# A change to a kernel

A Trainium2 kernel in raw Bass for eight cores. Each change is traced through the code before it is run; then its result is given, and at the end why.

## The inputs

From the reference program:

~~~python
D_MODEL = 1024
BATCH = 1
SEQ = 1024
DEPTH = 1
CHUNK = 64
CONV_DIM = 512
CONV_GROUPS = 8
CONV_WIDTH = 31
N_HEADS = 8
N_KV_HEADS = 2
HEAD_DIM = 64
GQA = N_HEADS // N_KV_HEADS
Q_DIM = N_HEADS * HEAD_DIM
KV_DIM = N_KV_HEADS * HEAD_DIM
MIX_DIM = CONV_DIM + Q_DIM
IN_DIM = 2 * CONV_DIM + Q_DIM + 2 * KV_DIM
WINDOW = 128
WINDOW_CHUNKS = WINDOW // CHUNK
BAND = WINDOW_CHUNKS * CHUNK
D_FF = 2816
N_SUB = 3
RES_WEIGHTS = (0.5, 1.0, 0.5)
EPS = 1e-6
NEG_INF = -1e30
kernel_name = "hymba_conformer_swa_sink_alibi_macaron"
_drawn_inputs = setup_inputs
def setup_inputs(seed: int = 0) -> dict:
    key = jax.random.key(seed)
    ks = jax.random.split(key, 20)
    f32 = jnp.float32
    def nrm(k, shape, fan_in):
        return jax.random.normal(k, shape, f32) * (fan_in ** -0.5)
    return {
        "x": jax.random.normal(ks[0], (BATCH, SEQ, D_MODEL), f32),
        "c": jax.random.normal(ks[1], (BATCH, D_MODEL), f32),
        "ada_w": nrm(ks[2], (DEPTH, D_MODEL, 3 * N_SUB * D_MODEL), D_MODEL),
        "ada_b": 0.01 * jax.random.normal(ks[3], (DEPTH, 3 * N_SUB * D_MODEL), f32),
        "norm_pre": 1.0 + 0.01 * jax.random.normal(ks[4], (DEPTH, N_SUB, D_MODEL), f32),
        "norm_post": 1.0 + 0.01 * jax.random.normal(ks[5], (DEPTH, N_SUB, D_MODEL), f32),
        "ffn1_w_gate": nrm(ks[6], (DEPTH, D_MODEL, D_FF), D_MODEL),
        "ffn1_w_up": nrm(ks[7], (DEPTH, D_MODEL, D_FF), D_MODEL),
        "ffn1_w_down": nrm(ks[8], (DEPTH, D_FF, D_MODEL), D_FF),
        "ffn2_w_gate": nrm(ks[9], (DEPTH, D_MODEL, D_FF), D_MODEL),
        "ffn2_w_up": nrm(ks[10], (DEPTH, D_MODEL, D_FF), D_MODEL),
        "ffn2_w_down": nrm(ks[11], (DEPTH, D_FF, D_MODEL), D_FF),
        "mix_w_in": nrm(ks[12], (DEPTH, D_MODEL, IN_DIM), D_MODEL),
        "conv_w": nrm(ks[13], (DEPTH, CONV_WIDTH, 1, CONV_DIM), CONV_WIDTH),
        "conv_b": 0.01 * jax.random.normal(ks[14], (DEPTH, CONV_DIM), f32),
        "conv_ln_g": 1.0 + 0.01 * jax.random.normal(ks[15], (DEPTH, CONV_DIM), f32),
        "conv_ln_b": 0.01 * jax.random.normal(ks[16], (DEPTH, CONV_DIM), f32),
        "attn_sinks": jax.random.normal(ks[17], (DEPTH, N_HEADS), f32),
        "mix_w_out": nrm(ks[18], (DEPTH, MIX_DIM, D_MODEL), MIX_DIM),
    }
def setup_inputs(seed=0):
    import zlib
    import numpy as np
    out = dict(_drawn_inputs(seed))
    spreads = {}
    factors = {'ada_b': 4.024,
     'norm_pre': 7.872,
     'norm_post': 8.0,
     'conv_b': 64.0,
     'conv_ln_g': 64.0,
     'conv_ln_b': 64.0,
     'attn_sinks': 8.0}
    for name, (base, spread) in spreads.items():
        noise = np.random.default_rng([zlib.crc32(name.encode()), seed]).standard_normal(out[name].shape)
        drawn = base * np.exp(spread * noise) if base else spread * noise
        out[name] = __import__('jax').numpy.asarray(drawn.astype(out[name].dtype))
    for name, factor in factors.items():
        out[name] = (out[name] * factor).astype(out[name].dtype)
    return out
~~~

## The kernel

This version passes the check below. Parts that the changes do not touch are left out, as marked.

~~~python
import numpy as np
import concourse.bass as bass
import concourse.mybir as mybir
from contextlib import ExitStack
from concourse.bass_utils import run_bass_kernel_spmd
F32, F32R = mybir.dt.float32, mybir.dt.float32r
ALU, ACT, AX = mybir.AluOpType, mybir.ActivationFunctionType, mybir.AxisListType
N_CORES = 8
P = 128
SEQ, D = 1024, 1024
KT = D // P
OWN = SEQ // N_CORES
CH = 64
HALO = CH
FF = 2816
NF = FF // P
NU = FF // (2 * P)
CONV, TAPS = 512, 31
CT = CONV // P
NH, HD = 8, 64
EPS = 1e-6
# ... lines 22 to 27 left out
TOK = (HALO + OWN, HALO + OWN, OWN)
# ... lines 29 to 38 left out
DIAGS = 24
ADA = KT // 2
ROW_MODS = {0: (0, 1, 2, 3), 5: (0, 1, 2, 3), 6: (2, 3), 7: (0, 1, 2, 3), 8: (0, 1, 2, 3)}
PAIR = 2 * P
# ... lines 43 to 85 left out
DVE_ADAS = [b for b in STREAM if b[0] == "ada" and b not in PE_ADAS]
HALVED = (("gu", 0), ("gu", 1))
EARLY = ("g2", 1, 0)
def build_program():
# ... lines 90 to 96 stand in the diff
    dn_d = [ext(f"dn{i}", [NF // 2, P, BLK]) for i in range(2)]
    in_d, out_d = ext("w_in", [NT // 2, P, BLK]), ext("w_out", [KT // 2, P, BLK])
    y_d = ext("y", [OWN, D], "ExternalOutput")
    ctx = ExitStack()
    def sb(name, shape, dt=F32):
        return ctx.enter_context(nc.sbuf_tensor(name, shape, dt))
    def sem(name):
        return ctx.enter_context(nc.semaphore(name))
    with ctx:
        raw = sb("raw", [P, RAW, BLK])
        w_hi, w_lo = sb("w_hi", [P, WS, BLK], F32R), sb("w_lo", [P, WS, BLK], F32R)
        h = sb("h", [P, KT * 2 * TOK[0]], F32R)
        act = sb("act", [P, 2 * 4 * P], F32R)
        x_own, x_halo = sb("x_own_sb", [P, D]), sb("x_halo_sb", [P, D])
# ... lines 111 to 116 stand in the diff
        silu_c = sb("silu_c", [P, D])
        silu_pad, tanh_col = sb("silu_pad", [P, KT, 32]), sb("tanh_col", [P, KT])
        silu_col = silu_pad[:, :, 0]
        mod_rows = silu_c[:, :]
        c_row = gate_b[0:1, :]
        gB, uB = sb("gB", [P, TOK[0]]), sb("uB", [P, TOK[0]])
        gs, us = sb("gs", [P, TOK[0]]), sb("us", [P, TOK[0]])
        th, sg, a_f = sb("th", [P, 2 * P]), sb("sg", [P, 2 * P]), sb("a_f", [P, 2 * P])
# ... lines 125 to 130 stand in the diff
        q_buf = hf_buf[:, 0:512].rearrange("p (c g t) -> p c g t", c=2, g=4)
        v_tok = hf_buf[:, 512:768].rearrange("p (c d) -> p c d", c=2)
        k_buf, v_buf = gB, uB
# ... lines 134 to 140 stand in the diff
        amul, gcol = sb("amul", [P, 3, KT]), sb("gcol", [P, 3, KT])
        ssq, root = sb("ssq", [P, 6, 2]), sb("root", [P, 6, 2])
        var, newt = sb("var", [P, 6, 2]), sb("newt", [P, 6, 2])
        half_ssq, mean0 = sb("half_ssq", [P, 3, 2]), sb("mean0", [P, 3])
        eps_col, loaded = sb("eps_col", [P, 1]), sb("loaded", [P, 8])
        sm = sb("sm", [P, 7, NH])
        maskadd = sb("maskadd", [P, 1])
        MX, NEGM, DIFF, SUMS, ES, DEN, RDEN = range(7)
        pgu = ctx.enter_context(nc.psum_tensor("pgu", [P, 4 * 512], F32))
        py = ctx.enter_context(nc.psum_tensor("py", [P, D], F32))
        ph = ctx.enter_context(nc.psum_tensor("ph", [P, D], F32))
        def bank(n):
            return pgu[:, n * 512:(n + 1) * 512]
        def h_view(s):
            return h[:, 0:KT * 2 * TOK[s]].rearrange("p (k c) -> p k c", k=KT)
        T = TOK[0]
        def act1(f):
            return hf_buf[:, (f % 4) * T:(f % 4 + 1) * T]
# ... lines 159 to 168 left out
        first_row = xn[:, 0:2 * PAIR].rearrange("p (i n) -> p i n", i=2)
        mod_bank = (ph, py, py, ph)
        mod_cols = (ph[:, 768:768 + KT], py[:, 512:512 + KT], py[:, 512:512 + KT], ph[:, 768:768 + KT])
        raw_in = [sem(f"raw_in{i}") for i in range(RAW)]
        c_in, cols_in, x_in, xh_in = sem("c_in"), sem("cols_in"), sem("x_in"), sem("xh_in")
        y_out = sem("y_out")
        const_r, dist_r, iota_r, lnh_r = sem("const_r"), sem("dist_r"), sem("iota_r"), sem("lnh_r")
        c_mm, thc_r, silu_r = sem("c_mm"), sem("thc_r"), sem("silu_r")
        thcol_r, silucol_r = sem("thcol_r"), sem("silucol_r")
# ... lines 178 to 184 stand in the diff
        half_r, mean0_r = sem("half_r"), sem("mean0_r")
        gB_r, uB_r, th_r = sem("gB_r"), sem("uB_r"), sem("th_r")
        g_sum, sg_r, u_sum, a_r = sem("g_sum"), sem("sg_r"), sem("u_sum"), sem("a_r")
# ... lines 188 to 194 stand in the diff
        tapd_r, tapp_r, tap_mm = sem("tapd_r"), sem("tapp_r"), sem("tap_mm")
        conv_v, conv_a = sem("conv_v"), sem("conv_a")
        vt_mm, vt_r = sem("vt_mm"), sem("vt_r")
        s_mm, s_r, mx_r, p_r, pn_r = sem("s_mm"), sem("s_r"), sem("mx_r"), sem("p_r"), sem("pn_r")
        pT_mm, pTa_r, pTv_r, o_mm = sem("pT_mm"), sem("pTa_r"), sem("pTv_r"), sem("o_mm")
        o_hi_r, o_lo_r = sem("o_hi_r"), sem("o_lo_r")
        mean_mm, cen_r, sq_r, var_mm = sem("mean_mm"), sem("cen_r"), sem("sq_r"), sem("var_mm")
        lroot_r, yn_r, lth_r, lf_r, c_hi_r, c_lo_r = sem("lroot_r"), sem("yn_r"), sem("lth_r"), sem("lf_r"), sem("c_hi_r"), sem("c_lo_r")
        out_mm, laf_r = sem("out_mm"), sem("laf_r")
        act_self, dve_self, pool_self = sem("act_self"), sem("dve_self"), sem("pool_self")
# ... lines 205 to 218 left out
        def diag_by(n):
            by = POOL_DIAG[:n + 1]
            return (tapp_r, sum(by)) if by[n] else (tapd_r, n + 1 - sum(by))
# ... lines 222 to 227 stand in the diff
        def t_bank(s, jj):
            if s == 0 and jj >= 2:
                return py[:, (jj - 2) * 512:(jj - 1) * 512]
            return bank(jj if s else jj + 2)
# ... lines 232 to 251 left out
        block = ctx.enter_context(nc.Block())
        @block.sync
        def _(sp):
# ... lines 255 to 261 stand in the diff
                if n >= RAW:
                    old = STREAM[n - RAW]
                    if old[0] == "ada":
                        if old in PE_ADAS:
                            sp.wait_ge(row_mm, PE_ADAS.index(old) + 1)
                        else:
                            sp.wait_ge(ada_used, 2 * (DVE_ADAS.index(old) + 1))
                    elif old[:2] == ("dn", 0):
                        sp.wait_ge(*used(old))
                    else:
                        wait_split(sp, old)
                dst, landed, _ = raw_at(b)
                sp.dma_start(dst, sources[b[0]](b)).then_inc(landed, 16)
            for n in range(2):
                d = slice(n * D // 2, (n + 1) * D // 2)
                sp.wait_ge(x1_r, 3 + n)
                sp.dma_start(y_d[:, d], x_own[:, d]).then_inc(y_out, 16)
            sp.wait_ge(y_out, 32)
        @block.gpsimd
        def _(pool):
            one = Chain(pool, pool_self)
# ... lines 283 to 298 left out
            def tap_diags(first, end):
                for n in range(first, end):
# ... lines 301 to 307 left out
                    nc.gpsimd.tensor_scalar(tapd[:, n % DIAGS, :], ident[:, :], tap_of(n), None, ALU.mult).then_inc(tapp_r, 1)
            tap_diags(0, PE_TAPS)
            pool.wait_ge(yn_r, 1)
            for ct in range(CT):
                last = nc.gpsimd.tensor_scalar(ybuf[:, P * ct:P * (ct + 1)], cacc[:, ct, :], lng_col[:, ct:ct + 1],
                                               lnb_col[:, ct:ct + 1], ALU.mult, ALU.add)
            last.then_inc(laf_r, 1)
        @block.scalar
        def _(a):
            one = Chain(a, act_self)
            act_fn = nc.scalar.activation
            def split_hi(b, first=0, end=BLK):
                src, landed, count = raw_at(b)
                a.wait_ge(landed, count)
# ... lines 322 to 332 stand in the diff
                if n >= 2:
                    a.wait_ge(col_mm, n - 1)
                act_fn(first_row[:, n % 2, :], first_at(n)[0], ACT.Copy).then_inc(row_r, 1)
            def group_rows(g):
# ... lines 337 to 341 left out
                width = PAIR * len(GROUPS[g])
                act_fn(mod_rows[:, 0:width], mod_bank[g][:, 0:width], ACT.Copy).then_inc(grp_r, 1)
            def load_table(fn):
                n = next(loads)
                act_fn(loaded[:, n:n + 1], eps_col[:, :], fn)
            def pre_norm(s):
                if s == 0:
                    a.wait_ge(const_r, 1)
# ... lines 350 to 364 stand in the diff
                n, T = 4 * s + jj, TOK[s]
                a.wait_ge(t_mm, n + 1)
                a.wait_ge(mods_r, mods_at(3 * s + 1, 2 * jj))
                if n >= 2:
                    a.wait_ge(h_lo_r, n - 1)
                for i in range(2):
                    j = 2 * jj + i
                    last = act_fn(hf[:, n % 2, i * T:(i + 1) * T], t_bank(s, jj)[:, i * T:(i + 1) * T], ACT.Identity,
                                  bias=modcol[:, 3 * s, j:j + 1], scale=amul[:, s, j:j + 1])
                one(last)
                act_fn(h_view(s)[:, 2 * jj:2 * jj + 2, 0:T],
                       hf[:, n % 2, 0:2 * T].rearrange("p (i t) -> p i t", i=2), ACT.Copy).then_inc(h_hi_r, 1)
            def ffn1():
                for f in range(NF):
# ... lines 379 to 385 left out
                    act_fn(gB[:, :], G[:, T:2 * T], ACT.Copy).then_inc(gB_r, 1)
# ... lines 387 to 389 left out
                    act_fn(th[:, 0:T], gs[:, :], ACT.Tanh, scale=0.5).then_inc(th_r, 1)
# ... lines 391 to 395 left out
                    act_fn(uB[:, :], up[:, T:2 * T], ACT.Copy).then_inc(uB_r, 1)
# ... lines 397 to 399 left out
            def act2_hi(f):
                a.wait_ge(a2_mm, f + 1)
                if f >= 2:
                    a.wait_ge(down_mm, NF // 2 + f - 2)
                act_fn(act2(f)[:, 0:2 * P], bank(2 + f % 2)[:, 0:2 * P], ACT.Copy).then_inc(act2_hi_r, 1)
            def ffn2():
                for f in range(NU):
# ... lines 407 to 416 left out
                    act_fn(th[:, :], bank(f % 2)[:, 0:2 * P], ACT.Tanh, scale=0.5).then_inc(th2_r, 1)
                    if f == GATE2:
                        gate(2)
                load_table(ACT.Sqrt)
                act2_hi(NU - 1)
            def gate(s):
                a.wait_ge(gb_mm, s + 1)
                if s:
# ... lines 425 to 430 stand in the diff
                    act_fn(sbuf_s[:, d], py[:, d], ACT.Square, accum_out=half_ssq[:, s, n:n + 1]).then_inc(half_r, 1)
                a.wait_ge(half_r, 2 * s + 2)
                a.wait_ge(mean0_r, s + 1)
# ... lines 434 to 447 stand in the diff
            first_copy(2)
            h_hi(0, 1)
            h_hi(0, 2)
# ... lines 451 to 464 left out
            def tile(ti):
# ... lines 466 to 469 left out
                own = HALO if kind == "q" else 0
                act_fn(tB[:, ti % 2, own:], bank(ti % 4)[:, T + own:2 * T], ACT.Copy,
                       scale=float(HD) ** -0.5 if kind == "q" else 1.0).then_inc(tB_r, 1)
                if kind == "b":
# ... lines 474 to 476 left out
                    act_fn(th[:, 0:T], gs[:, :], ACT.Tanh, scale=0.5).then_inc(pth_r, 1)
            def tap_diags(first, end):
                for n in range(first, end):
# ... lines 480 to 485 left out
                    act_fn(tapd[:, n % DIAGS, :], ident[:, :], ACT.Copy,
                           scale=tap_of(n)).then_inc(tapd_r, 1)
            done = 0
            for ti in range(GLU):
# ... lines 490 to 495 left out
                done = min(done + 3, DIAGS)
# ... lines 497 to 508 left out
            act_fn(ybuf[:, 0:512], cacc[:, :, :].rearrange("p c t -> p (c t)"), ACT.Square).then_inc(sq_r, 1)
            tile(GLU + 2)
            a.wait_ge(var_mm, 1)
            act_fn(ln_root[:, :], ph[:, 640:768], ACT.Sqrt, bias=eps_col[:, :], scale=1.0 / CONV).then_inc(lroot_r, 1)
# ... lines 513 to 518 left out
            for ct in range(CT):
                last = act_fn(ybuf[:, 512 + P * ct:512 + P * (ct + 1)], cacc[:, ct, :], ACT.Tanh,
                              bias=lnb_col[:, ct:ct + 1], scale=lng_col[:, ct:ct + 1])
            last.then_inc(lth_r, 1)
            a.wait_ge(vt_mm, 1)
            act_fn(v_tok[:, :, :], ph[:, 256:512].rearrange("p (c d) -> p c d", c=2), ACT.Copy).then_inc(vt_r, 1)
            a.wait_ge(lf_r, 1)
            act_fn(mix_c[:, :, 0:OWN], ybuf[:, 512:1024].rearrange("p (c t) -> p c t", c=CT),
                   ACT.Copy).then_inc(c_hi_r, 1)
            split_hi(("g2", 0, 0))
            for kv in range(2):
                heads = slice(4 * kv, 4 * kv + 4)
                a.wait_ge(mx_r, kv + 1)
                for i in range(4 * kv, 4 * kv + 4):
                    act_fn(s_view[:, i, :], s_view[:, i, :], ACT.Exp, bias=sm[:, NEGM, i:i + 1],
                           accum_out=sm[:, SUMS, i:i + 1])
                act_fn(sm[:, ES, heads], sm[:, DIFF, heads], ACT.Exp).then_inc(p_r, 1)
            load_table(ACT.Sqrt)
            a.wait_ge(pT_mm, 1)
            act_fn(pT[:, 0:512], bank(2), ACT.Copy).then_inc(pTa_r, 1)
            a.wait_ge(o_mm, 1)
            act_fn(mix_a[:, :, 0:OWN].rearrange("p g (c t) -> p c g t", c=2),
                   bank(0).rearrange("p (c g t) -> p c g t", c=2, g=4), ACT.Copy).then_inc(o_hi_r, 1)
# ... lines 542 to 550 left out
        def _(dve):
            one = Chain(dve, dve_self)
            TTo, TS, STT = nc.vector.tensor_tensor, nc.vector.tensor_scalar, nc.vector.scalar_tensor_tensor
            def split_lo(b):
                dve.wait_ge(hi_r, split_at(b))
                hi, lo = split_of(b)
                TTo(lo, raw_at(b)[0], hi.bitcast(F32), ALU.subtract).then_inc(lo_r, 1)
            def split_lo_half(b, half):
                at = slice(half * D, (half + 1) * D)
                dve.wait_ge(hi_r, split_at(b) - 1 + half)
                hi, lo = split_of(b)
                TTo(lo[:, at], raw_at(b)[0][:, at], hi[:, at].bitcast(F32), ALU.subtract).then_inc(lo_r, 1)
            def ada(b, r):
                src, landed, count = raw_at(b)
# ... lines 565 to 568 left out
                STT(half, half, 1.0, silu_c[:, :], ALU.mult, ALU.mult,
                    accum_out=modacc[:, m, j:j + 1]).then_inc(ada_used, 1)
# ... lines 571 to 576 left out
            def modulation(m, first, end, group=None):
                s, part, at = m // 3, m % 3, slice(first, end)
# ... lines 579 to 583 left out
                elif m == 0:
                    dve.wait_ge(col_mm, end // 2)
                    sums = first_at(first // 2)[1]
                else:
                    dve.wait_ge(ada_used, 2 * (DVE_ADAS.index(("ada", ADA * m + (end - 1) // 2)) + 1))
# ... lines 589 to 592 left out
                if part == 1:
                    one(ins)
                    ins = STT(amul[:, s, at], modcol[:, m, at], 1.0, of(NPRE + KT * s),
                              ALU.add, ALU.mult)
                if part == 2:
                    one(ins)
                    ins = STT(gcol[:, s, at], modcol[:, m, at], RES[s], of(NPOST + KT * s), ALU.mult, ALU.mult)
                ins.then_inc(mods_r, 1)
            def gate_diag(s):
                dve.wait_ge(mods_r, mods_at(3 * s + 2))
                for j in range(KT):
                    last = TS(gate_buf[s][:, j * P:(j + 1) * P], ident[:, :], gcol[:, s, j:j + 1], None, ALU.mult)
# ... lines 605 to 614 stand in the diff
                def middle(self):
                    dve.wait_ge(dve_self, self.at)
                    self.at = one.mark(STT(self.t, self.y, self.v, self.y, ALU.mult, ALU.mult))
                def end(self):
                    dve.wait_ge(dve_self, self.at)
                    self.at = one.mark(STT(self.y, self.t, 3.0, self.y, ALU.subtract, ALU.mult))
                def ready(self):
                    dve.wait_ge(dve_self, self.at)
                def all(self):
                    self.middle()
                    self.end()
                    self.ready()
            def first_norms():
                dve.wait_ge(ssq_r, 1)
                own = InverseNorm(r_x, 0, 0)
                dve.wait_ge(ssqh_r, 1)
                halo = InverseNorm(r_x, 0, 1)
# ... lines 632 to 641 stand in the diff
                dve.wait_ge(t_mm, n + 1)
                dve.wait_ge(mods_r, mods_at(3 * s + 1, 2 * jj))
                if n >= 2:
                    dve.wait_ge(h_lo_r, n - 1)
                for i in range(2):
                    j = 2 * jj + i
                    last = TS(hf[:, n % 2, i * T:(i + 1) * T], t_bank(s, jj)[:, i * T:(i + 1) * T],
                              amul[:, s, j:j + 1], modcol[:, 3 * s, j:j + 1], ALU.mult, ALU.add)
                one(last)
                input_at[n] = one.mark(nc.vector.tensor_copy(
                    h_view(s)[:, 2 * jj:2 * jj + 2, 0:T], hf[:, n % 2, 0:2 * T].rearrange("p (i t) -> p i t", i=2)))
            def h_lo(s, jj):
                n, T = 4 * s + jj, TOK[s]
                if INPUT_BY[s][jj] == "V":
                    dve.wait_ge(dve_self, input_at[n])
# ... lines 657 to 659 left out
                TTo(hv[:, :, T:2 * T], hf[:, n % 2, 0:2 * T].rearrange("p (i t) -> p i t", i=2),
                    hv[:, :, 0:T].bitcast(F32), ALU.subtract).then_inc(h_lo_r, 1)
# ... lines 662 to 666 left out
            def ffn1():
                late = []
                for f in range(NF):
# ... lines 670 to 672 left out
                    TTo(gs[:, :], G[:, 0:T], gB[:, :], ALU.add).then_inc(g_sum, 1)
# ... lines 674 to 682 left out
                    STT(sg[:, 0:T], th[:, 0:T], 1.0, gs[:, :], ALU.add, ALU.mult).then_inc(sg_r, 1)
                    dve.wait_ge(uB_r, f + 1)
                    TTo(us[:, :], up[:, 0:T], uB[:, :], ALU.add).then_inc(u_sum, 1)
# ... lines 686 to 689 left out
                    STT(act1(f), us[:, :], 0.5, sg[:, 0:T], ALU.mult, ALU.mult).then_inc(a_r, 1)
                    for b, r in halves[-1:]:
                        ada(b, r)
            def act2_lo(f):
                dve.wait_ge(act2_hi_r, f + 1)
                at = act2(f)
                TTo(at[:, 2 * P:4 * P], bank(2 + f % 2)[:, 0:2 * P], at[:, 0:2 * P].bitcast(F32),
                    ALU.subtract).then_inc(act2_lo_r, 1)
            def ffn2():
                for f in range(NU):
# ... lines 700 to 709 left out
                    STT(sg[:, :], th[:, :], 1.0, gate_up[:, 0:2 * P], ALU.add, ALU.mult).then_inc(sg2_r, 1)
# ... lines 711 to 713 left out
                    STT(a_f[:, :], sg[:, :], 0.5, gate_up[:, 2 * P:4 * P], ALU.mult, ALU.mult).then_inc(a2_r, 1)
                act2_lo(NU - 1)
            def residual(s):
                dve.wait_ge(gb_r, s + 1)
                for n in range(2):
                    d = slice(n * 512, (n + 1) * 512)
                    dve.wait_ge(half_r, 2 * s + n + 1)
                    if n == 0:
                        TS(mean0[:, s:s + 1], half_ssq[:, s, 0:1], 1.0 / D, EPS, ALU.mult, ALU.add).then_inc(mean0_r, 1)
                    at = one.mark(TTo(xn[:, d], py[:, d], gate_b[:, d], ALU.mult))
                dve.wait_ge(mean0_r, s + 1)
                dve.wait_ge(ssq_r, 2 * s + 2)
                InverseNorm(r_y, 2 * s + 1, 0, halves=s).all()
                dve.wait_ge(dve_self, at)
                parts = 2 if s == 2 else 1
                for n in range(parts):
                    d = slice(n * D // parts, (n + 1) * D // parts)
# ... lines 731 to 761 stand in the diff
                TS(cols[:, LNG:LNG + CT], cols[:, LNG:LNG + CT], -0.25, None, ALU.mult)
                TS(cols[:, LNB:LNB + CT], cols[:, LNB:LNB + CT], 0.5, None, ALU.mult).then_inc(lnh_r, 1)
# ... lines 764 to 770 stand in the diff
                nc.vector.tensor_copy(dist[:, 0, HALO:P], dist[:, 1, HALO:P]).then_inc(dist_r, 1)
            dve.wait_ge(thcol_r, 1)
            dve.wait_ge(const_r, 1)
            STT(silu_col[:, :], tanh_col[:, :], 1.0, cols[:, CCOL:CCOL + KT], ALU.add, ALU.mult).then_inc(silucol_r, 1)
            constants()
            dve.wait_ge(thc_r, 1)
            STT(silu_c[:, :], ybuf[:, :], 1.0, pgu[:, 0:D], ALU.add, ALU.mult).then_inc(silu_r, 1)
            dve.wait_ge(silu_r, 1)
# ... lines 779 to 796 left out
            h_lo(0, 3)
            for half in range(2):
                split_lo_half(HALVED[1], half)
# ... lines 800 to 806 stand in the diff
            dve.wait_ge(lnh_r, 1)
            dve.wait_ge(dist_r, 1)
            chain = [0, 0]
            def conv_tap(ct, tap):
                src = u_buf[:, ct, HALO - TAPS + 1 + tap:HALO - TAPS + 1 + tap + OWN]
# ... lines 812 to 819 left out
                else:
                    dve.wait_ge(dve_self, chain[tap % 2])
                    ins = STT(to, src, wt, to, ALU.mult, ALU.add)
                chain[tap % 2] = one.mark(ins)
                if tap == TAPS - 1:
                    dve.wait_ge(dve_self, one.n)
                    TTo(cacc[:, ct, :], cacc[:, ct, :], codd[:, :], ALU.add).then_inc(conv_v, 1)
            def tile(ti):
# ... lines 828 to 831 left out
                if kind == "b":
                    TTo(gs[:, :], b[:, 0:T], lo, ALU.add).then_inc(tile_r, 1)
                elif kind == "a":
                    TTo(us[:, :], b[:, 0:T], lo, ALU.add).then_inc(tile_r, 1)
# ... lines 836 to 838 left out
                    TS(u_buf[:, j, 0:HALO], u_buf[:, j, 0:HALO], valid, None, ALU.mult).then_inc(u_r, 1)
                elif kind in "kv":
                    TTo((k_buf if kind == "k" else v_buf)[:, :], b[:, 0:T], lo, ALU.add).then_inc(tile_r, 1)
                else:
                    own = slice(HALO, T)
                    STT(q_buf[:, :, j, :], b[:, own].rearrange("p (c t) -> p c t", c=2), float(HD) ** -0.5,
                        lo[:, own].rearrange("p (c t) -> p c t", c=2), ALU.mult, ALU.add).then_inc(tile_r, 1)
            taps = [(ct, tap) for ct in CONV_DVE for tap in range(TAPS)]
            done = 0
# ... lines 848 to 885 left out
            dve.wait_ge(gb_mm, 2)
            nc.vector.tensor_copy(gate_b[:, :], py[:, :]).then_inc(gb_r, 1)
# ... lines 888 to 890 left out
            STT(ybuf[:, 512:1024], ybuf[:, 512:1024], 1.0, ybuf[:, 0:512], ALU.add, ALU.mult).then_inc(lf_r, 1)
# ... lines 892 to 901 left out
            TTo(mix_c[:, :, OWN:2 * OWN], ybuf[:, 512:1024].rearrange("p (c t) -> p c t", c=CT),
                mix_c[:, :, 0:OWN].bitcast(F32), ALU.subtract).then_inc(c_lo_r, 1)
            for kv in range(2):
# ... lines 905 to 908 left out
                dve.wait_ge(dve_self, scores_at)
# ... lines 910 to 912 left out
                TTo(sm[:, DIFF, heads], sink, mx, ALU.subtract).then_inc(mx_r, 1)
# ... lines 914 to 923 left out
            nc.vector.tensor_copy(pT[:, 512:1024], bank(3)).then_inc(pTv_r, 1)
# ... lines 925 to 937 left out
        def _(pe):
            mm = nc.tensor.matmul
            def transposes(s):
                T = TOK[s]
# ... lines 942 to 958 stand in the diff
                    pe.wait_ge(landed, count)
                    for k in tiles:
                        last = mm(ph[0:1, i * PAIR:(i + 1) * PAIR], silu_col[:, k:k + 1], src[:, k * PAIR:(k + 1) * PAIR],
                                  start=k == 0, stop=k == KT - 1)
                    if k == KT - 1:
                        last.then_inc(row_mm, 1)
            def group_mm(g, blocks):
# ... lines 966 to 972 stand in the diff
                    last.then_inc(row_mm, 1)
# ... lines 974 to 980 stand in the diff
                pe.wait_ge(landed, count)
                if n >= 2:
                    pe.wait_ge(mods_r, mods_at(1, 2 * (n - 2)))
                for k in range(KT):
                    q = slice(32 * (k % 4), 32 * (k % 4) + 32)
                    last = mm(first_at(n)[0][q, :], silu_pad[:, k, :], src[:, k * PAIR:(k + 1) * PAIR],
# ... lines 987 to 994 left out
            def first_unit(n, *chunks):
                hi, lo = split_of(("gu", 0))
                pe.wait_ge(silu_r, 1)
                pe.wait_ge(lo_r, n + 1)
                for jj in chunks:
                    pe.wait_ge(h_lo_r, jj + 1)
                    last = project(bank(n), 0, hi[:, n * D:(n + 1) * D], lo[:, n * D:(n + 1) * D],
                                   range(2 * jj, 2 * jj + 2))
# ... lines 1003 to 1008 stand in the diff
                first_cols(0)
                first_cols(1)
                first_rows(2)
# ... lines 1012 to 1018 left out
            def project(dst, s, whi, wlo, tiles=range(KT), own=False):
                hv = h_view(s)
                for k in tiles:
                    w = slice(k * P, (k + 1) * P)
                    at, h_k, h_hi = dst[:, 0:2 * T], hv[:, k, :], hv[:, k, 0:T]
                    to = dst[:, 0:T]
                    if own:
                        at, h_k = (x.rearrange("p (c t) -> p c t", c=2)[:, :, HALO:T] for x in (at, h_k))
# ... lines 1027 to 1049 left out
            def rows_out(tiles, first, stop, done=None):
# ... lines 1051 to 1058 left out
                if not stop:
                    last.then_inc(done, 1)
            def halves(b):
                return [[x[:, r * D:(r + 1) * D] for x in split_of(b)] for r in range(2)]
            def dn_half(f):
                src, landed, count = raw_at(("dn", 0, f // 2))
                pe.wait_ge(landed, count)
                return src[:, (f % 2) * D:(f % 2 + 1) * D]
            def own_rows(f):
                w = dn_half(f)
                pe.wait_ge(a_r, f + 1)
                for n in range(2):
                    d = slice(n * 512, (n + 1) * 512)
                    last = mm(py[:, d], act1(f)[:, HALO:T], w[:, d], start=f == 0, stop=f == NF - 1)
                    if f == NF - 1:
                        last.then_inc(py_mm, 1)
                if f % 2 and f < NF - 1:
# ... lines 1076 to 1086 stand in the diff
                b = ("dn", 1, f)
                wait_split(pe, b)
                pe.wait_ge(act2_lo_r, f + 1)
                at = act2(f)
                rows_out([(at[:, r * P:(r + 1) * P], at[:, (2 + r) * P:(3 + r) * P], *halves(b)[r]) for r in range(2)],
                         f == 0, f == NU - 1, down_mm)
            def gate(s):
                pe.wait_ge(gdiag_r, s + 1)
                for first in range(0, D, PAIR):
                    d = slice(first, first + PAIR)
                    last = mm((pgu, py, ph)[s][:, d], ones[:, :], gate_buf[s][:, d], start=True, stop=True)
                last.then_inc(gb_mm, 1)
            def ffn1():
                for f in range(1, NF):
# ... lines 1101 to 1103 left out
                            halo_rows(f - 3)
                        own_rows(f - 2)
                own_rows(NF - 2)
                pe.wait_ge(u_sum, NF - 1)
# ... lines 1108 to 1117 stand in the diff
                    pe.wait_ge(act2_lo_r, f - 1)
                for r in range(2):
                    last = nc.tensor.transpose(bank(2 + f % 2)[:, r * P:(r + 1) * P], a_f[:, r * P:(r + 1) * P], ident[:, :])
# ... lines 1121 to 1153 left out
            pe.wait_ge(c_in, 16)
            for n in range(2):
                last = mm(bank(n), ones[0:1, :], c_row[:, n * 512:(n + 1) * 512], start=True, stop=True)
            last.then_inc(c_mm, 1)
# ... lines 1158 to 1166 stand in the diff
                if ti % 2 == 0:
                    wait_split(pe, b)
                if ti >= 4:
                    pe.wait_ge(tile_r, ti - 3)
                hi, lo = (x[:, (ti % 2) * D:(ti % 2 + 1) * D] for x in split_of(b))
                project(bank(ti % 4), 1, hi, lo, own=TILES[ti][0] == "q").then_inc(proj_mm, 1)
# ... lines 1173 to 1244 left out
            for kv in range(2):
                rows = slice(kv * HD, (kv + 1) * HD)
# ... lines 1247 to 1262 left out
            for kv in range(2):
                pe.wait_ge(pTv_r if kv else pTa_r, 1)
                for c in range(2):
                    at = (4 * kv + 2 * c) * P
# ... lines 1267 to 1276 left out
def kernel(x, c, ada_w, ada_b, norm_pre, norm_post, ffn1_w_gate, ffn1_w_up, ffn1_w_down,
# ... lines 1278 to 1280 left out
        return np.asarray(v, dtype=np.float32)
# ... lines 1282 to 1297 left out
    both = np.stack([arr(w)[0].reshape(2, KT // 2, P, NU, 2 * P) for w in (ffn2_w_gate, ffn2_w_up)], axis=4)
# ... lines 1299 to 1305 left out
    for kind, j in TILES:
        at = starts[kind](j)
        order += [np.arange(s, s + P // len(at)) for s in at]
    shared["w_in"] = pairs(feature_tiles(arr(mix_w_in)[0][:, np.concatenate(order)]))
    rows = []
    for kt in range(KT):
        at = [kt * P] if kt < CT else [CONV + (kt - 4) * HD, CONV + kt * HD]
        rows += [np.arange(s, s + P // len(at)) for s in at]
    shared["w_out"] = pairs(arr(mix_w_out)[0][np.concatenate(rows)].reshape(KT, P, D))
    head = np.array([[4 * kv + 2 * g + hh for kv in range(2) for _ in range(2) for g in range(2)] for hh in range(2)])
    sink = arr(attn_sinks)[0][np.repeat(head, CH, axis=0)]
    const = np.concatenate([columns(arr(ada_b)[0]), columns(arr(norm_pre)[0]), columns(arr(norm_post)[0]),
                            columns(arr(conv_w)[0]), columns(conv_b), columns(conv_ln_g), columns(conv_ln_b), sink], axis=1)
    c_cols = columns(arr(c).reshape(D))
    tokens = arr(x)[0]
    maps = []
    for n in range(N_CORES):
# ... lines 1323 to 1329 stand in the diff
    res = run_bass_kernel_spmd(_PROGRAM["nc"], maps, core_ids=list(range(N_CORES)))
    return np.concatenate([r["y"] for r in res.results], axis=0).reshape(np.shape(x))
~~~

## The check

Each version is built for the chip and then run in the instruction-level simulator with its race detector on. The run must end, and the outputs must be finite and agree with the reference within bounds. A version can fail by a data race, a semaphore race, a deadlock, NaN or inf, wrong values, a read of memory that it has not written, or a refusal by the build. The simulator fills memory that was never written with NaN and refuses most reads of bytes that still belong to an earlier tile.

## Change 1, to the kernel above

~~~diff
--- before.py
+++ after.py
@@ -90,7 +90,7 @@
     nc = bass.Bass("TRN2", target_bir_lowering=False)
     def ext(name, shape, kind="ExternalInput"):
         return nc.dram_tensor(name, shape, F32, kind=kind).ap()
-    x_own_d, x_halo_d = ext("x_own", [OWN, D]), ext("x_halo", [HALO, D])
+    x_own_d, x_halo_d = ext("x_own", [OWN, D]), ext("x_halo", [P, D // 2])
     c_d, cols_d = ext("c_row", [1, D]), ext("cols", [P, NCOLS])
     ada_d = ext("ada", [4 * NM, P, BLK])
     gu_d, g2_d = ext("gu", [NF, P, BLK]), ext("g2", [NU, 2, P, BLK])
@@ -111,6 +111,7 @@
         work = sb("work", [P, 3 * D])
         xn = work[:, 0:D]
         ybuf, sbuf_s = work[:, D:2 * D], work[:, 2 * D:3 * D]
+        gate_h, yh = ybuf[:, 0:D // 2], ybuf[:, D // 2:D]
         tapd = work[:, :].rearrange("p (n k) -> p n k", n=DIAGS)
         gate_b = sb("gate_b", [P, D])
         pT = xn
@@ -125,6 +126,7 @@
         hf_buf = sb("hf_buf", [P, 2 * 2 * TOK[0]])
         hf = hf_buf[:, :].rearrange("p (n t) -> p n t", n=2)
         tB = sb("tB", [P, 2, TOK[0]])
+        xh = x_halo[:, 0:D // 2]
         u_buf = x_halo[:, 0:CT * (HALO + OWN)].rearrange("p (c t) -> p c t", c=CT)
         codd, ln_root = x_halo[:, 768:768 + OWN], x_halo[:, 896:896 + OWN]
         cacc = sb("cacc", [P, CT, OWN])
@@ -134,7 +136,8 @@
         ln_r, ln_var = sb("ln_r", [P, OWN]), sb("ln_var", [P, OWN])
         dist = sb("dist", [P, 2, P])
         slopes = sb("slopes", [P, 4])
-        ident, ones, fold = sb("ident", [P, P]), sb("ones", [P, P]), sb("fold", [P, HALO])
+        ident, ones, fold = sb("ident", [P, P]), sb("ones", [P, P]), sb("fold", [P, P])
+        hats = tB[:, :, 0:P]
         cols = sb("cols_sb", [P, NCOLS])
         modacc, modcol = sb("modacc", [P, NM, KT]), sb("modcol", [P, NM, KT])
         r_x, r_y = sb("r_x", [P, 2]), sb("r_y", [P, 2])
@@ -178,7 +181,7 @@
         row_mm, row_r, col_mm, grp_r = sem("row_mm"), sem("row_r"), sem("col_mm"), sem("grp_r")
         ada_used, mods_r = sem("ada_used"), sem("mods_r")
         hi_r, lo_r = sem("hi_r"), sem("lo_r")
-        ssq_r, ssqh_r, rx_r, xhat_r, xhath_r = sem("ssq_r"), sem("ssqh_r"), sem("rx_r"), sem("xhat_r"), sem("xhath_r")
+        ssq_r, ssqh_r, xhat_r, xhath_r = sem("ssq_r"), sem("ssqh_r"), sem("xhat_r"), sem("xhath_r")
         t_mm, h_hi_r, h_lo_r = sem("t_mm"), sem("h_hi_r"), sem("h_lo_r")
         gate_mm, up_mm, g2_mm, down_mm = sem("gate_mm"), sem("up_mm"), sem("g2_mm"), sem("down_mm")
         halo_mm, py_mm = sem("halo_mm"), sem("py_mm")
@@ -188,7 +191,7 @@
         th2_r, sg2_r, a2_r, a2_mm, act2_hi_r, act2_lo_r = (
             sem("th2_r"), sem("sg2_r"), sem("a2_r"), sem("a2_mm"), sem("act2_hi_r"), sem("act2_lo_r"))
         gdiag_r, gb_mm, gb_r = sem("gdiag_r"), sem("gb_mm"), sem("gb_r")
-        yh_r, fold_mm = sem("yh_r"), sem("fold_mm")
+        hsq_r, hs_mm, gh_r, fold_r = sem("hsq_r"), sem("hs_mm"), sem("gh_r"), sem("fold_r")
         x1_r, x1h_r = sem("x1_r"), sem("x1h_r")
         proj_mm, tB_r, tile_r = sem("proj_mm"), sem("tB_r"), sem("tile_r")
         pth_r, u_r = sem("pth_r"), sem("u_r")
@@ -222,6 +225,10 @@
         def raw_at(b):
             n = AT[b]
             return raw[:, n % RAW, :], raw_in[n % RAW], 16 * (n // RAW + 1)
+        def group_at(g, i):
+            return (i + 2) % 4 if g == 0 else i
+        def halo_sum(n):
+            return bank(2)[:, 508 + n:509 + n]
         def first_at(n):
             at = 512 * (n % 2)
             return ph[:, at:at + PAIR], ph[:, at + PAIR:at + PAIR + 2]
@@ -255,7 +262,7 @@
             sp.dma_start(c_row[:, :], c_d).then_inc(c_in, 16)
             sp.dma_start(cols[:, :], cols_d).then_inc(cols_in, 16)
             sp.dma_start(x_own[:, :], x_own_d).then_inc(x_in, 16)
-            sp.dma_start(x_halo[0:HALO, :], x_halo_d).then_inc(xh_in, 16)
+            sp.dma_start(xh, x_halo_d).then_inc(xh_in, 16)
             sources = {"ada": lambda b: ada_d[b[1]], "gu": lambda b: gu_d[b[1]], "g2": lambda b: g2_d[b[1], b[2]],
                        "dn": lambda b: dn_d[b[1]][b[2]], "in": lambda b: in_d[b[1]], "out": lambda b: out_d[b[1]]}
             for n, b in enumerate(STREAM):
@@ -322,11 +329,14 @@
                 if WN[b] >= WS:
                     a.wait_ge(*used(WEIGHTS[WN[b] - WS]))
                 act_fn(split_of(b)[0][:, first:end], src[:, first:end], ACT.Copy).then_inc(hi_r, 1)
-            def sum_sq(n, src, col, rows, done):
-                total = ssq[0:rows, n, col:col + 1]
-                one(act_fn(sbuf_s[0:rows, :], src, ACT.Square, accum_out=total))
-                act_fn(root[0:rows, n, col:col + 1], total, ACT.Sqrt, bias=eps_col[0:rows, :],
-                       scale=1.0 / D).then_inc(done, 1)
+            def sum_sq(n):
+                one(act_fn(sbuf_s[:, :], x_own[:, :], ACT.Square, accum_out=ssq[:, n, 0:1]))
+                act_fn(root[:, n, 0:1], ssq[:, n, 0:1], ACT.Sqrt, bias=eps_col[:, :], scale=1.0 / D).then_inc(ssq_r, 1)
+            def halo_sq(n, src):
+                act_fn(sbuf_s[:, 0:D // 2], src, ACT.Square, accum_out=ssq[:, n, 1:2]).then_inc(hsq_r, 1)
+            def halo_root(n):
+                a.wait_ge(hs_mm, n + 1)
+                act_fn(root[:, n, 1:2], halo_sum(n), ACT.Sqrt, bias=eps_col[:, :], scale=1.0 / D).then_inc(ssqh_r, 1)
             loads = iter(range(8))
             def first_copy(n):
                 a.wait_ge(row_mm, n + 1)
@@ -350,15 +360,12 @@
                     a.wait_ge(x_in, 16)
                 else:
                     a.wait_ge(x1_r, s)
-                sum_sq(2 * s, x_own[:, :], 0, P, ssq_r)
+                sum_sq(2 * s)
                 if s < 2:
                     a.wait_ge(*((x1h_r, 1) if s else (xh_in, 16)))
-                    sum_sq(2 * s, x_halo[0:HALO, :], 1, HALO, ssqh_r)
+                    halo_sq(2 * s, xh)
+                    halo_root(2 * s)
                 load_table(ACT.Tanh)
-            def first_hats():
-                a.wait_ge(rx_r, 1)
-                act_fn(ybuf[:, :], x_own[:, :], ACT.Copy, scale=r_x[:, 0:1]).then_inc(xhat_r, 1)
-                act_fn(sbuf_s[0:HALO, :], x_halo[0:HALO, :], ACT.Copy, scale=r_x[0:HALO, 1:2]).then_inc(xhath_r, 1)
             def h_hi(s, jj):
                 if INPUT_BY[s][jj] == "V":
                     return
@@ -425,6 +432,13 @@
                     a.wait_ge(x1_r, s)
                 act_fn(gate_b[:, :], (pgu[:, 0:2 * 512], py[:, :], ph[:, :])[s], ACT.Copy).then_inc(gb_r, 1)
             def post_norm(s):
+                if s == 0:
+                    for n in range(2):
+                        at = slice(n * HALO, (n + 1) * HALO)
+                        last = act_fn(gate_h[at, :], pgu[at, n * 512:(n + 1) * 512], ACT.Copy)
+                    last.then_inc(gh_r, 1)
+                    a.wait_ge(halo_mm, 1)
+                    halo_sq(1, ph[:, 0:512])
                 for n in range(2):
                     d = slice(n * 512, (n + 1) * 512)
                     a.wait_ge(py_mm, 2 * s + n + 1)
@@ -434,14 +448,12 @@
                 act_fn(root[:, 2 * s + 1, 0:1], half_ssq[:, s, 1:2], ACT.Sqrt, bias=mean0[:, s:s + 1],
                        scale=1.0 / D).then_inc(ssq_r, 1)
                 if s == 0:
-                    a.wait_ge(fold_mm, 2)
-                    sum_sq(1, pgu[0:HALO, 2 * 512:4 * 512], 1, HALO, ssqh_r)
+                    halo_root(1)
             a.wait_ge(cols_in, 16)
             act_fn(tanh_col[:, :], cols[:, CCOL:CCOL + KT], ACT.Tanh, scale=0.5).then_inc(thcol_r, 1)
             a.wait_ge(c_mm, 1)
             act_fn(ybuf[:, :], pgu[:, 0:D], ACT.Tanh, scale=0.5).then_inc(thc_r, 1)
             pre_norm(0)
-            first_hats()
             for n in range(2):
                 first_copy(n)
             h_hi(0, 0)
@@ -605,10 +617,11 @@
                 last.then_inc(gdiag_r, 1)
             class InverseNorm:
                 def __init__(self, dst, n, col, halves=None):
+                    total = halo_sum(n) if col else ssq[:, n, 0:1]
                     at = slice(col, col + 1)
                     self.y, self.v, self.t = dst[:, at], var[:, n, at], newt[:, n, at]
                     if halves is None:
-                        TS(self.v, ssq[:, n, at], 1.0 / D, EPS, ALU.mult, ALU.add)
+                        TS(self.v, total, 1.0 / D, EPS, ALU.mult, ALU.add)
                     else:
                         STT(self.v, half_ssq[:, halves, 1:2], 1.0 / D, mean0[:, halves:halves + 1], ALU.mult, ALU.add)
                     self.at = one.mark(nc.vector.reciprocal(self.y, root[:, n, at]))
@@ -632,10 +645,15 @@
                 own.middle()
                 halo.middle()
                 own.end()
-                dve.wait_ge(dve_self, halo.at)
-                STT(halo.y, halo.t, 3.0, halo.y, ALU.subtract, ALU.mult).then_inc(rx_r, 1)
+                halo.end()
+                own.ready()
+                own_hat()
+                halo.ready()
+                halo_hat()
             def own_hat():
-                TS(ybuf[:, :], x_own[:, :], r_x[:, 0:1], None, ALU.mult).then_inc(xhat_r, 1)
+                TS(hats[:, 0, :], ident[:, :], r_x[:, 0:1], None, ALU.mult).then_inc(xhat_r, 1)
+            def halo_hat():
+                TS(hats[:, 1, :], ident[:, :], r_x[:, 1:2], None, ALU.mult).then_inc(xhath_r, 1)
             input_at = [0] * 12
             def h_full(s, jj):
                 n, T = 4 * s + jj, TOK[s]
@@ -731,31 +749,22 @@
                     STT(x_own[:, d], xn[:, d], r_y[:, 0:1], x_own[:, d], ALU.mult, ALU.add).then_inc(x1_r, 1)
             def second_input():
                 dve.wait_ge(ssqh_r, 2)
-                halo = InverseNorm(r_y, 1, 1)
-                dve.wait_ge(x1_r, 1)
-                TTo(xn[0:HALO, :], pgu[0:HALO, 2 * 512:4 * 512], gate_b[0:HALO, :], ALU.mult)
-                halo.all()
-                STT(x_halo[0:HALO, :], xn[0:HALO, :], r_y[0:HALO, 1:2], x_halo[0:HALO, :], ALU.mult,
-                    ALU.add).then_inc(x1h_r, 1)
+                InverseNorm(r_y, 1, 1).all()
+                STT(xh, yh, r_y[:, 1:2], xh, ALU.mult, ALU.add).then_inc(x1h_r, 1)
                 dve.wait_ge(ssq_r, 3)
                 InverseNorm(r_x, 2, 0).all()
-                dve.wait_ge(fold_mm, 2)
                 own_hat()
                 dve.wait_ge(ssqh_r, 3)
                 InverseNorm(r_x, 2, 1).all()
-                for n in range(2):
-                    d = slice(n * D // 2, (n + 1) * D // 2)
-                    TS(sbuf_s[0:HALO, d], x_halo[0:HALO, d], r_x[0:HALO, 1:2], None, ALU.mult).then_inc(xhath_r, 1)
+                halo_hat()
             def third_input():
                 dve.wait_ge(ssq_r, 5)
                 InverseNorm(r_x, 4, 0).all()
                 own_hat()
-            def halo_copy():
+            def halo_gate():
                 dve.wait_ge(halo_mm, 1)
-                dve.wait_ge(gb_mm, 1)
-                for n in range(2):
-                    d = slice(n * 512, (n + 1) * 512)
-                    nc.vector.tensor_copy(ybuf[:, d], ph[:, d]).then_inc(yh_r, 1)
+                dve.wait_ge(gh_r, 1)
+                TTo(yh, ph[:, 0:512], gate_h, ALU.mult)
             def constants():
                 TS(cols[:, NPRE:NPRE + 6 * KT], cols[:, NPRE:NPRE + 6 * KT], -0.5, None, ALU.mult)
                 TS(cols[:, TAPC:TAPC + TAPS * CT], cols[:, TAPC:TAPC + TAPS * CT], 0.5, None, ALU.mult)
@@ -764,7 +773,8 @@
                 dve.wait_ge(lnh_r, 1)
                 dve.wait_ge(iota_r, 2)
                 dve.wait_ge(const_r, 1)
-                TTo(fold[:, :], ident[:, 0:HALO], ident[:, HALO:P], ALU.add)
+                for n in range(2):
+                    TTo(fold[:, n * HALO:(n + 1) * HALO], ident[:, 0:HALO], ident[:, HALO:P], ALU.add).then_inc(fold_r, 1)
                 TS(maskadd[:, :], valid, 1.0, NEG, ALU.subtract, ALU.mult)
                 one(STT(dist[:, 1, :], dist[:, 1, :], -1.0, dist[:, 1, :], ALU.mult, ALU.max))
                 TS(dist[:, 0, 0:HALO], dist[:, 1, 0:HALO], valid, maskadd[:, 0:1], ALU.mult, ALU.add)
@@ -800,7 +810,7 @@
             ffn1()
             adas(ADA1[NF - 2])
             split_lo(("in", 2))
-            halo_copy()
+            halo_gate()
             residual(0)
             second_input()
             h_input(1)
@@ -942,17 +952,24 @@
                 pe.wait_ge(xhat_r, s + 1)
                 if s == 1:
                     pe.wait_ge(gb_r, 1)
-                    pe.wait_ge(x1h_r, 1)
-                for jj in range(4):
-                    if s < 2:
-                        pe.wait_ge(xhath_r, (1, 2 + jj // 2)[s])
-                    for i in range(2):
-                        d = slice((2 * jj + i) * P, (2 * jj + i + 1) * P)
-                        if s < 2:
-                            nc.tensor.transpose(t_bank(s, jj)[:, i * T:i * T + HALO], sbuf_s[0:HALO, d],
-                                                ident[0:HALO, 0:HALO])
-                        last = nc.tensor.transpose(t_bank(s, jj)[:, (i + 1) * T - OWN:(i + 1) * T], ybuf[:, d], ident[:, :])
-                    last.then_inc(t_mm, 1)
+                    pe.wait_ge(gh_r, 1)
+                for j in range(KT):
+                    at = (j % 2 + 1) * T
+                    last = mm(t_bank(s, j // 2)[:, at - OWN:at], x_own[:, j * P:(j + 1) * P], hats[:, 0, :], start=True, stop=True)
+                    if s == 2 and j % 2:
+                        last.then_inc(t_mm, 1)
+                if s < 2:
+                    pe.wait_ge(xhath_r, s + 1)
+                    for j in range(KT):
+                        rows = slice(j // 4 * HALO, (j // 4 + 1) * HALO)
+                        last = mm(t_bank(s, j // 2)[:, j % 2 * T:j % 2 * T + HALO], xh[rows, j % 4 * P:(j % 4 + 1) * P],
+                                  hats[rows, 1, rows], start=True, stop=True)
+                        if j % 2:
+                            last.then_inc(t_mm, 1)
+            def halo_total(n):
+                pe.wait_ge(fold_r, 2)
+                pe.wait_ge(hsq_r, n + 1)
+                mm(halo_sum(n), fold[:, :], ssq[:, n, 1:2], start=True, stop=True).then_inc(hs_mm, 1)
             def row_part(m, blocks, tiles=range(KT)):
                 for i in blocks:
                     src, landed, count = raw_at(("ada", ADA * m + i))
@@ -966,7 +983,7 @@
                 for i in blocks:
                     src, landed, count = raw_at(GROUPS[g][i])
                     pe.wait_ge(landed, count)
-                    dst = mod_bank[g][:, i * PAIR:(i + 1) * PAIR]
+                    dst = mod_bank[g][:, group_at(g, i) * PAIR:(group_at(g, i) + 1) * PAIR]
                     for k in range(KT):
                         q = slice(32 * (k % 4), 32 * (k % 4) + 32)
                         last = mm(dst[q, :], silu_pad[:, k, :], src[:, k * PAIR:(k + 1) * PAIR], start=k < 4, stop=k >= 4)
@@ -974,7 +991,8 @@
             def group_down(g):
                 pe.wait_ge(grp_r, g + 1)
                 for j in range(2 * len(GROUPS[g])):
-                    last = mm(mod_cols[g][:, j:j + 1], mod_rows[:, j * P:(j + 1) * P], ones[:, 0:1], start=True, stop=True)
+                    at = 2 * group_at(g, j // 2) + j % 2
+                    last = mm(mod_cols[g][:, j:j + 1], mod_rows[:, at * P:(at + 1) * P], ones[:, 0:1], start=True, stop=True)
                 last.then_inc(col_mm, 1)
             def first_rows(n):
                 src, landed, count = raw_at(ADA0[n])
@@ -1003,6 +1021,7 @@
                 if jj == 3:
                     last.then_inc((gate_mm, up_mm)[n], 1)
             def start():
+                halo_total(0)
                 first_rows(0)
                 transposes(0)
                 first_rows(1)
@@ -1076,11 +1095,11 @@
                     last.then_inc(down_mm, 1)
             def halo_rows(f):
                 pe.wait_ge(a_r, f + 2)
-                for n in range(2):
-                    d = slice(n * 512, (n + 1) * 512)
-                    for i in range(2):
-                        last = mm(ph[i * HALO:(i + 1) * HALO, d], act1(f + i)[:, 0:HALO], dn_half(f + i)[:, d],
-                                  start=f == 0, stop=f == NF - 2)
+                for i in range(2):
+                    w = dn_half(f + i)
+                    for n in range(2):
+                        last = mm(ph[n * HALO:(n + 1) * HALO, 0:512], act1(f + i)[:, 0:HALO], w[:, n * 512:(n + 1) * 512],
+                                  start=f + i == 0, stop=f + i == NF - 1)
                 if f == NF - 2:
                     last.then_inc(halo_mm, 1)
             def down2(f):
@@ -1108,10 +1127,6 @@
                 gate(0)
                 halo_rows(NF - 2)
                 own_rows(NF - 1)
-                for n in range(2):
-                    pe.wait_ge(yh_r, n + 1)
-                    mm(pgu[0:HALO, (2 + n) * 512:(3 + n) * 512], fold[:, :], ybuf[:, n * 512:(n + 1) * 512],
-                       start=True, stop=True).then_inc(fold_mm, 1)
             def act_rows(f):
                 pe.wait_ge(a2_r, f + 1)
                 if f >= 2:
@@ -1158,9 +1173,12 @@
             pe.wait_ge(silucol_r, 1)
             start()
             ffn1()
-            group_mm(0, range(4))
-            pe.wait_ge(x1_r, 1)
+            group_mm(0, range(0, 2))
+            halo_total(1)
+            pe.wait_ge(x1h_r, 1)
+            group_mm(0, range(2, 4))
             group_mm(1, range(0, 2))
+            halo_total(2)
             transposes(1)
             def tile(ti):
                 b = ("in", ti // 2)
@@ -1323,7 +1341,7 @@
         halo = tokens[n * OWN - HALO:n * OWN] if n else np.zeros((HALO, D), np.float32)
         there = np.full((P, 1), 1.0 if n else 0.0, np.float32)
         maps.append({**shared, "x_own": np.ascontiguousarray(tokens[n * OWN:(n + 1) * OWN]),
-                     "x_halo": np.ascontiguousarray(halo),
+                     "x_halo": np.ascontiguousarray(np.concatenate([halo[:, :D // 2], halo[:, D // 2:]])),
                      "cols": np.ascontiguousarray(np.concatenate([const, there, c_cols], axis=1))})
     if "nc" not in _PROGRAM:
         _PROGRAM["nc"] = build_program()
~~~

### Trace

1. The hunks, in order.
 - `x_halo` becomes [P, 512]: features 0–511 on partitions 0–63, the rest on 64–127.
 - `gate_h`, `yh` alias the two halves of `ybuf`; `xh` aliases `x_halo[:, 0:512]`.
 - `fold` grows to [P, P]; `hats` aliases `tB[:, :, 0:P]`.
 - Semaphores: `rx_r`, `yh_r`, `fold_mm` go; `hsq_r`, `hs_mm`, `gh_r`, `fold_r` come.
 - `group_at` permutes group 0; `halo_sum(n)` is column 508+n of `bank(2)`.
 - The halo DMA, `sum_sq`, `halo_sq`, `halo_root`, `pre_norm`, `post_norm` change; `first_hats` goes.
 - `InverseNorm` takes its halo total from PSUM; `first_norms`, `own_hat`, `halo_hat`, `second_input`, `halo_gate`, `fold` change.
 - `transposes` becomes matmuls against diagonal `hats`; `halo_total` is new; `group_mm`/`group_down` use `group_at`; `halo_rows` writes `ph[:, 0:512]`; the fold matmuls go; PE order after `ffn1` changes; the host splits the halo.

2. Layout. The host concatenates `halo[:, :512]` over `halo[:, 512:]`, giving 128 rows. For feature tile j, `rows` is 0–63 for j=0..3 and 64–127 for j=4..7, with columns `j % 4 * P`. Tile 5 therefore reads columns 128–255 of the second half, which are features 640–767. `hats[rows, 1, rows]` is a 64×64 diagonal. The values are right.

3. The total. `fold[k, m]` is 1 where k and m agree modulo 64, so `fold.T @ ssq[:, n, 1:2]` gives every partition the sum over both halves. `fold_r` reaches 2 after both pieces. The `hsq_r` order is n=0 (pre_norm 0), 1 (post_norm 0), 2 (pre_norm 1), matching PE's waits 1, 2, 3; `hs_mm` reaches 1, 2, 3 with ACT waiting n+1. Counts agree.

4. Row tiles. Do the halo matmuls from partitions 0–63 and 64–127 meet in one bank? For s=0, j=0..3 go to banks 2 and 3, j=4..7 to the two `py` banks. For s=1 they go to `bank(0)`, `bank(1)` and then `bank(2)`, `bank(3)`. Within one call the two row tiles never share a bank, so the warning about different row tiles does not apply there.

5. Group 0. `group_at` sends i=0,1,2,3 to positions 2,3,0,1. Blocks 0 and 1 fill `ph[:, 512:1024]`, outside the halo rows' `ph[:, 0:512]`; blocks 2 and 3 come after `x1h_r`. That increment follows `halo_gate` and ACT's `halo_sq(1)` through `ssqh_r`, so both readers of `ph[:, 0:512]` are finished. `group_down` reads `2 * group_at(g, j // 2) + j % 2`, undoing the permutation. `x1h_r` also follows `x1_r` on DVE, which protects `py` for group 1.

6. Aliases. `hats` sits in `tB`; ACT's first `tB` write waits for a projection that PE issues after `transposes(1)`. `u_buf` over `xh` is likewise written after those reads. `yh` is written by `halo_gate` and read after `InverseNorm(...).all()`, whose later DVE completions cover it. `gate_h` is covered by `gh_r`.

7. Does `halo_sum(0)` in `bank(2)` meet `transposes(0)`, whose first target is `bank(jj + 2)` = `bank(2)`? PE waits `xhat_r` 1. In `first_norms`, DVE waits `ssqh_r` 1 and builds `halo = InverseNorm(r_x, 0, 1)`; `halo.middle()` waits for the reciprocal after the PSUM read; only later does `own_hat()` increment `xhat_r`. ACT's square root from `halo_sum(0)` is behind `ssqh_r` too. Closed.

8. `halo_sum(1)`: PE writes column 509 after `own_rows(NF - 1)`, whose `a_r` wait puts the last reads of `G` behind it. Its readers are ACT `halo_root(1)` and DVE `TS`, and PE then waits `x1h_r`, which follows both. PE's next work is group 0 and group 1, in `ph` and `py`. Closed.

9. `halo_sum(2)`: the same question for s=1. In `second_input` the order is `InverseNorm(r_x, 2, 0).all()`, `own_hat()` giving `xhat_r` 2, then `dve.wait_ge(ssqh_r, 3)`, then `InverseNorm(r_x, 2, 1)`, whose `TS` reads column 510 of `bank(2)`. Here `xhat_r` comes before the halo read, the reverse of step 7.
 PE issues `halo_total(2)` and then `transposes(1)`, which waits `xhat_r` 2, `gb_r` 1 and `gh_r` 1. All three can already be met. The loop j=0..7 then writes `t_bank(1, j // 2)` = `bank(j // 2)`; j=4 writes `bank(2)` columns 64–191 and j=5 columns 256–383, over all 128 partitions. The wait `xhath_r` 2 stands after this loop.

10. Is there another edge from the two readers to j=4? ACT's `halo_root(2)` starts on `hs_mm` 3 and increments `ssqh_r`, for which PE never waits. DVE's `TS` leads to `xhath_r`, awaited too late. `gb_r` 1 and `gh_r` 1 are earlier ACT events. So PE writes `bank(2)` with nothing ordering it against ACT's square root or DVE's `TS`, on the same bank and all four quadrants. The columns differ, but the Trainium skill (PSUM — Partial Sum Buffer) says that a different address in the same bank and quadrant still collides, and that accesses must be guarded by bank. The question stays open: an unordered bank conflict.

11. A lesser place: `halo_sq(1, ph[:, 0:512])` writes `sbuf_s[:, 0:512]`, then the loop's n=0 square writes the same bytes with only a `py_mm` wait between. `py_mm` does not depend on `hsq_r`. The bytes are scratch and their values harmless; whether the detector objects is uncertain.

12. Deadlock: ACT in `pre_norm(1)` now needs PE past `group_mm(1, range(0, 2))`, so past those blocks landing. The stream order deciding this is left out, and no printed line closes a cycle.

13. Weighing: values, counts and aliases hold. The unguarded `bank(2)` access in `transposes(1)` stands on every core, since no wait covers it; the `sbuf_s` rewrite is weaker and of the same kind. A detector that needed real overlap in time could let it through, because j=0..3 come first. The forecast is a data race, as a PSUM bank conflict between PE's own-token matmuls and the reads of `halo_sum(2)`.

Verdict before the run: it fails with a data race (chance of passing: 21 in 100).

### Result

The version failed with a data race.

~~~text
PsumBankConflict: PSUM bank conflict (core 0): DVE READ(ph) and the earlier Activation READ(ph) both use PSUM bank 6, partitions 0-31, and nothing orders them: the earlier instruction is Activation instruction #118 and engine DVE is only synchronized with Activation instructions through #117.
Prior Instruction I-663 : ACT Activation out=[dt.float32@work_set+2048:[[3072, 128], [1, 512]], dt.float32@ssq_set+3:[[12, 128], [1, 1]]] in=[dt.float32@ph_set:[[1024, 128], [1, 512]], 0, 1, 0] func=ActivationFunctionType.Square  update:S[hsq_r]++1
Current Instruction I-1528 : DVE TensorTensor out=[dt.float32@work_set+1536:[[3072, 128], [1, 512]]] in=[dt.float32@ph_set:[[1024, 128], [1, 512]], dt.float32@work_set+1024:[[3072, 128], [1, 512]]] op=AluOpType.mult 
~~~

## Trying a fix

The message pairs two reads of `ph[:, 0:512]`, PSUM bank 6. Activation instruction #118 is `halo_sq(1, ph[:, 0:512])`, which increments `hsq_r`; the DVE read is the `TTo(yh, ph[:, 0:512], gate_h, ALU.mult)` added in `halo_gate`. DVE waits for `halo_mm` 1 and `gh_r` 1, but `gh_r` comes from the copy before the square, hence "only synchronized ... through #117". `hsq_r` 2 supplies the missing edge, and ACT never waits for `halo_gate` first. The same change leaves PE free to write `bank(2)` in `transposes(1)` before the readers of `halo_sum(2)` finish; `xhath_r` 2 must precede that loop. It also lets ACT rewrite `sbuf_s[:, 0:512]` behind only a `py_mm` wait; a wait on `hsq_r` 2 orders the two squares.

~~~diff
--- before.py
+++ after.py
@@ -440,4 +440,5 @@
                     a.wait_ge(halo_mm, 1)
                     halo_sq(1, ph[:, 0:512])
+                    a.wait_ge(hsq_r, 2)
                 for n in range(2):
                     d = slice(n * 512, (n + 1) * 512)
@@ -765,4 +766,5 @@
                 dve.wait_ge(halo_mm, 1)
                 dve.wait_ge(gh_r, 1)
+                dve.wait_ge(hsq_r, 2)
                 TTo(yh, ph[:, 0:512], gate_h, ALU.mult)
             def constants():
@@ -954,4 +956,5 @@
                     pe.wait_ge(gb_r, 1)
                     pe.wait_ge(gh_r, 1)
+                    pe.wait_ge(xhath_r, 2)
                 for j in range(KT):
                     at = (j % 2 + 1) * T
~~~

`hsq_r` reaches 2 exactly at the square of `ph[:, 0:512]`, so the DVE read follows it. `xhath_r` 2 follows `ssqh_r` 3 and DVE's own read of `halo_sum(2)`, covering both readers of `bank(2)`; `halo_total(2)` is issued earlier, so the wait closes no cycle. No count or buffer changes. The remaining risk is a hidden alias or the stream order between `group_mm` blocks and ACT's wait for `hs_mm` 3, both resting on left-out lines. Chance of passing: 77 in 100.

The patched version passed the check.

The pass confirms `dve.wait_ge(hsq_r, 2)` for the reported pair of reads, which is a cure; the patched version was not run on a chip. The other two waits were not tested alone, so the run does not show that the check needs either. The `xhath_r` wait gives up the overlap of all eight own-token matmuls of `transposes(1)` with the making of the halo hat, though only j=4 and j=5 write `bank(2)`.

## Why change 1 failed

The deciding rule is on the Trainium skill's page "PSUM — Partial Sum Buffer": two engines may not touch one bank × quadrant unordered, reads against reads included. An increment on a compute instruction orders the compute that its engine issued up to the incrementing instruction, and nothing issued later.

Before the change, only DVE, in `halo_copy`, read the halo rows in `ph`. PE's fold matmuls waited for `yh_r` from those copies, and ACT's square waited for `fold_mm` 2. DVE's read of the folded banks in turn waited for `ssqh_r` 2.

A chip would be harmed if the reads overlap: by that page, ScalarE-read with VectorE-read raised `PSUM_COLLISION` on 20/20 executes, and colliding readers mostly get wrong data. The failing version itself was not run on a chip.

The trace in hindsight. The outcome was reached by a wrong cause: steps 9, 10 and 13 blame PE's writes of `bank(2)` against the reads of `halo_sum(2)`, while the reported pair is ACT and DVE reading `ph`.

Step 5 checks when `ph[:, 0:512]` may be rewritten, calling both readers "finished", but never asks whether the two readers are ordered with each other.

Step 6's "`gate_h` is covered by `gh_r`" is true of the `gate_h` bytes, but the step does not go on to the `ph` operand of the same instruction.

Step 10's gap is real in the printed code but no message reports it; the patched version closes it with the `xhath_r` wait. Step 11's doubt about `sbuf_s` is not settled, because the patched version adds a wait there too. Step 12's deadlock, which rested on left-out lines, did not occur in the patched version.

To carry over. When a change gives two engines an access to the same PSUM bank and quadrant, reads included, check that one is ordered after the other, directly or through a third engine. The chain of waits must start at a semaphore incremented by the other's accessing instruction itself or by a later compute instruction on that engine, or at or behind an explicit drain on that engine, not by the instruction before it or by their common producer.
